# A change to a kernel

A Trainium2 kernel in raw Bass. Each change is traced through the code before it is run; then its result is given, and at the end why.

## The inputs

From the reference program:

~~~python
D_MODEL = 1024
BATCH = 1
SEQ = 128
DEPTH = 2
DEC_BATCH = 1
DEC_SEQ = 512
PAST_LEN = 128
GRID_W = 64
N_MIXERS = 4
DEEPNORM_ALPHA = (2.0 * DEPTH) ** 0.25
DEEPNORM_BETA = (8.0 * DEPTH) ** -0.25
ADA_CHUNKS = 6
NORM_EPS = 1e-5
M_HEADS = 4
M_DK = 128
M_DV = 256
M_CHUNK = 64
M_FGATE_BIAS = 3.0
G_HEADS = 4
G_DK = 128
G_DV = 256
G_GATE_RANK = 16
G_GATE_NORM = 16.0
G_CHUNK = 32
NA_HEADS = 16
NA_HD = 64
NA_ROWS = 8
NA_COLS = 16
NA_BAND = 2 * NA_COLS
NA_NCB = GRID_W // NA_COLS
MLA_HEADS = 16
MLA_Q_LORA = 512
MLA_KV_LORA = 256
MLA_NOPE = 64
MLA_ROPE = 32
MLA_VD = 64
ROPE_BASE = 10000.0
Q_BLOCK = 128
PEER_HEADS = 8
PEER_NKEYS = 128
PEER_EXPERTS = PEER_NKEYS * PEER_NKEYS
PEER_KDIM = 256
PEER_HALF = PEER_KDIM // 2
PEER_TOPK = 16
PEER_TBLOCK = 128
kernel_name = 'hybrid_diffusion_trunk_step'
~~~

The reference program's inputs, by name, type and shape:

~~~text
x_prompt: float32 [1, 128, 1024]
x_sample: float32 [1, 512, 1024]
c: float32 [1, 1024]
c_ctx: float32 [1024]
state_mlstm_C: float32 [1, 2, 4, 128, 256]
state_mlstm_n: float32 [1, 2, 4, 128]
state_mlstm_m: float32 [1, 2, 4]
state_gla_S: float32 [1, 2, 4, 128, 256]
cache_na_k: float32 [1, 128, 16, 64]
cache_na_v: float32 [1, 128, 16, 64]
cache_mla_ckv: float32 [1, 128, 256]
cache_mla_kpe: float32 [1, 128, 32]
ada_w: float32 [2, 1024, 6144]
ada_b: float32 [2, 6144]
ln_mix_g: float32 [2, 1024]
ln_mix_b: float32 [2, 1024]
ln_ffn_g: float32 [2, 1024]
ln_ffn_b: float32 [2, 1024]
mlstm_w_in: float32 [1024, 3088]
mlstm_b_gate: float32 [16]
mlstm_norm_w: float32 [1024]
mlstm_w_out: float32 [1024, 1024]
gla_w_in: float32 [1024, 3104]
gla_w_gate2: float32 [2, 16, 512]
gla_b_gate2: float32 [2, 512]
gla_norm_w: float32 [256]
gla_w_out: float32 [1024, 1024]
na_w_in: float32 [1024, 3072]
na_rpb: float32 [16, 15, 31]
na_w_out: float32 [1024, 1024]
mla_w_in: float32 [1024, 800]
mla_q_norm: float32 [512]
mla_w_qup: float32 [512, 1536]
mla_kv_norm: float32 [256]
mla_w_kvup: float32 [256, 2048]
mla_w_out: float32 [1024, 1024]
peer_w_q: float32 [2, 1024, 2048]
peer_subkeys: float32 [2, 8, 2, 128, 128]
peer_u: float32 [2, 16384, 1024]
peer_v: float32 [2, 16384, 1024]
~~~

## The kernel

This version passes the check below. Parts that the changes do not touch are left out, as marked.

~~~python
from contextlib import ExitStack
import numpy as np
import concourse.bass as bass
from concourse import mybir
F32 = mybir.dt.float32
U32 = mybir.dt.uint32
ALU = mybir.AluOpType
ACT = mybir.ActivationFunctionType
AX = mybir.AxisListType
P = 128
D = 1024
KD = D // P
HALF = 512
SEQ, DEC_SEQ = 128, 512
NT = (SEQ + DEC_SEQ) // P
LAYERS = 2
CHUNKS = 6
ALPHA = (2.0 * LAYERS) ** 0.25
EPS = 1e-5
NH, DK, DV = 4, 128, 256
HV = NH * DV
NP_ = 2 * NH * DK + 2 * HV
NG = NP_ // HALF
NEG = -1.0e30
EH, TOPK, NKEYS = 8, 16, 128
# ... lines 26 to 28 left out
NB, BL = 4, 32
RING = 8
def constants():
    i, j = np.arange(P)[:, None], np.arange(P)[None, :]
    parts = {
# ... lines 34 to 43 left out
    at, where = 0, {}
# ... lines 45 to 50 left out
def allocate(nc, ctx, const_cols):
    m = Mem()
    def sb(name, shape, dt=F32):
        return ctx.enter_context(nc.sbuf_tensor(name, shape, dt))
    m.X = sb("X", [P, NT, D])
    m.mod = sb("mod", [P, 3, 2, D])
    m.lnw = sb("lnw", [P, 2, D])
    m.cst = sb("cst", [P, const_cols])
    m.big = sb("big", [P, 2 * RING * D])
    m.wrk = sb("wrk", [P, 14336])
    m.W = m.wrk[:, 0:8192].rearrange("p (s k n) -> p s k n", s=2, k=KD)
    m.hT = m.wrk[:, 8192:13312].rearrange("p (t k n) -> p t k n", t=NT, k=KD)
    m.H = m.wrk[:, 8192:13312].rearrange("p (t n) -> p t n", t=NT)
    m.y = sb("y", [P, D])
    m.yT = sb("yT", [P, KD, P])
    m.proj = m.big[:, 0:NT * NP_].rearrange("p (t n) -> p t n", t=NT)
    m.gates = sb("gates", [P, NT, 32])
    m.stat = sb("stat", [P, 64])
    m.scr = sb("scr", [P, 512])
    m.qk = sb("qk", [P, 4 * HALF])
    m.hot = sb("hot", [P, 2 * TOPK * TOPK])
    m.qhT = sb("qhT", [P, 2, 2 * P])
    m.route_gate = sb("route_gate", [P, NT * EH * TOPK])
    m.ps = ctx.enter_context(nc.psum_tensor("ps", [P, 8, HALF], F32))
    m.diag = sb("diag", [P, D])
    m.silu_c = m.diag[:, 0:32 * KD].rearrange("p (k c) -> p k c", k=KD)
    return m
class Stage:
    def __init__(self, nc, name):
        self.nc, self.name, self.sems, self.ctx = nc, name, [], ExitStack()
    def sem(self, name):
        self.sems.append(self.nc.alloc_semaphore(f"{self.name}_{name}"))
        return self.sems[-1]
    def block(self):
        return self.ctx.enter_context(self.nc.Block())
    def __enter__(self):
        return self
    def __exit__(self, *failed):
        self.ctx.__exit__(*failed)
# ... lines 90 to 153 stand in the diff
            act.activation(ex, cv, ACT.Exp, scale=-1.0).then_inc(c_step, 1)
        @block.vector
        def _(dve):
            dve.memset(cs, 0.0).then_inc(cleared, 1)
            dve.memset(bias, 0.0).then_inc(cleared, 1)
            dve.wait_ge(c_step, 1)
            dve.tensor_scalar(ex, ex, 1.0, None, ALU.add).then_inc(c_step, 1)
            dve.wait_ge(c_step, 2)
            dve.reciprocal(ex, ex).then_inc(c_step, 1)
            dve.wait_ge(c_step, 3)
# ... lines 164 to 175 stand in the diff
    gate = (ACT.Sigmoid, ACT.Silu)[layer]
    w = w_in.rearrange("(k p) n -> p k n", p=P)
    BANKS = 5
    with Stage(nc, f"proj{layer}") as st:
        w_full = [st.sem("w_full0"), st.sem("w_full1")]
        rows_in = [st.sem("rows_in_prompt"), st.sem("rows_in_latents")]
        wg_full, ps_full, ps_read, modulated, transposed, copied = (
            st.sem(n) for n in ("wg_full", "ps_full", "ps_read", "modulated", "transposed", "copied"))
        wg = m.yT[:].rearrange("p k n -> p (k n)")[:, 0:KD * 32].rearrange("p (k g) -> p k g", k=KD)[:, :, 0:G]
        block = st.block()
        @block.sync
        def _(sp):
            for c in range(2):
                for n in (1, 0):
                    row = a["rows"][layer, c, n * D:(n + 1) * D]
                    sp.dma_start(m.mod[:, n, c, :], row.partition_broadcast(P)).then_inc(rows_in[c], 16)
            def load(it, first):
                for s in range(2):
                    if not first:
                        sp.wait_ge(ps_full, (it * 2 + s - 1) * NT)
                    sp.dma_start(m.W[:, s], w[:, :, bass.ds((it * 2 + s) * HALF, HALF)]).then_inc(w_full[s], 16)
            load(0, True)
            sp.dma_start(wg, w[:, :, NP_:NP_ + G]).then_inc(wg_full, 16)
            with sp.Fori(1, NG // 2) as it:
                load(it, False)
        @block.vector
        def _(dve):
            for t in range(NT):
                c = min(t, 1)
                if t < 2:
                    dve.wait_ge(rows_in[c], 32)
                if t > 0:
                    dve.wait_ge(transposed, t)
                dve.scalar_tensor_tensor(out=m.y[:], in0=m.mod[:, 1, c, :], scalar=1.0, in1=m.X[:, t, :], op0=ALU.add,
                                         op1=ALU.mult).then_inc(modulated, 1)
                dve.wait_ge(modulated, t * 2 + 1)
                dve.tensor_tensor(m.y[:], m.y[:], m.mod[:, 0, c, :], ALU.add).then_inc(modulated, 1)
        @block.tensor
        def _(pe):
            def transpose(t):
                pe.wait_ge(modulated, t * 2 + 2)
                if t > 0:
                    pe.wait_ge(copied, t)
                for k in range(KD):
                    tr = pe.transpose(m.ps[:, 5 + k // 4, (k % 4) * P:(k % 4 + 1) * P], m.y[:, k * P:(k + 1) * P],
                                      m.ident)
                tr.then_inc(transposed, 1)
            def products(it, first):
                for s in range(2):
                    pe.wait_ge(w_full[s], it * 16 + 16)
                    for t in range(NT):
                        u = s * NT + t
                        if first and s == 0:
                            if t < NT - 1:
                                transpose(t + 1)
                            pe.wait_ge(copied, t + 1)
                        if not first or u >= BANKS:
                            pe.wait_ge(ps_read, it * 2 * NT + u - BANKS + 1)
                        for k in range(KD):
                            mm = pe.matmul(m.ps[:, u % BANKS, :], m.hT[:, t, k, :], m.W[:, s, k, :],
                                           start=k == 0, stop=k == KD - 1)
                        mm.then_inc(ps_full, 1)
# ... lines 238 to 242 left out
            for t in range(NT):
                for k in range(KD):
                    mm = pe.matmul(m.ps[:, 7, t * G:(t + 1) * G], m.hT[:, t, k, :], wg[:, k, :],
# ... lines 246 to 248 left out
        def _(act):
            def read(it, func, copies=()):
                for s in range(2):
                    for t in range(NT):
                        u = s * NT + t
                        if s == 0 and t + 1 in copies:
                            copy(t + 1)
                        act.wait_ge(ps_full, it * 2 * NT + u + 1)
                        act.activation(m.proj[:, t, bass.ds((it * 2 + s) * HALF, HALF)],
                                       m.ps[:, u % BANKS, :], func).then_inc(ps_read, 1)
            def copy(t):
                act.wait_ge(transposed, t + 1)
                act.copy(m.hT[:, t, :, :].rearrange("p k n -> p (k n)"),
                         m.ps[:, 5:7, :].rearrange("p b n -> p (b n)")).then_inc(copied, 1)
            copy(0)
            read(0, ACT.Copy, range(1, NT))
            with act.Fori(1, NG // 2 - 1) as it:
                read(it, ACT.Copy)
            read(NG // 2 - 1, gate)
            act.wait_ge(ps_full, NG * NT + 1)
            act.copy(m.gates[:, :, 0:G], m.ps[:, 7, 0:NT * G].rearrange("p (t g) -> p t g", t=NT)).then_inc(ps_read, 1)
def view_constants(m, where):
    view = lambda name: m.cst[:, where[name][0]:where[name][0] + where[name][1]]
    m.ident = view("ident")
# ... lines 273 to 281 left out
    m.first = view("first")
# ... lines 283 to 287 left out
        self.sem, self.steps = sem, steps.split()
    def at(self, i, step):
        return i * len(self.steps) + self.steps.index(step) + 1
def is_first(i):
    return isinstance(i, int) and i == 0
# ... lines 293 to 296 left out
def mlstm_scan(nc, m, a):
    FW, BW = 0, 1
    base = [m.wrk[:, 0:8192], m.mod[:].rearrange("p a c n -> p (a c n)")]
    at = [0]
    def part(n):
        at[0] += n
        return [b[:, at[0] - n:at[0]] for b in base]
    qk, qT, kT, E, ST, kw, qs, qsT = part(2 * HALF), *(part(HALF) for _ in range(7))
    C = part(NH * DV)
# ... lines 306 to 315 left out
    G = m.gates[:, :, 0:16].rearrange("p t (d k h) -> p d k t h", d=2, k=2)
# ... lines 317 to 319 left out
    bank = lambda d, j: m.ps[:, 4 * d + j, :]
# ... lines 321 to 323 left out
    with Stage(nc, "mlstm") as st:
# ... lines 325 to 332 left out
        pre, cleared, stored, state_in, gate_in, m_swapped = (
            st.sem(n) for n in ("pre", "cleared", "stored", "state_in", "gate_in", "m_swapped"))
        block = st.block()
        @block.sync
        def _(sp):
            sp.dma_start(bg, a["mlstm_b_gate"].partition_broadcast(P)).then_inc(gate_in, 16)
            for d in range(2):
                sp.dma_start(m_in[d], a["state_mlstm_m"][0, d].partition_broadcast(P)).then_inc(gate_in, 16)
            sp.wait_ge(m_swapped, 4)
            with nc.allow_non_contiguous_dma(reason="normaliser rows of 4 bytes"):
                for d in range(2):
                    sp.wait_ge(dve_[d].sem, dve_[d].at(0, "n_new"))
                    sp.dma_start(a["new_C"][0, d].rearrange("h k v -> k h v"), heads(C[d])).then_inc(stored, 16)
                    sp.dma_start(a["new_n"][0, d].rearrange("h k -> k h"), n_st[d]).then_inc(stored, 16)
                    sp.dma_start(a["new_m"][0, d:d + 1], m_out[d][0:1, :]).then_inc(stored, 16)
                sp.wait_ge(stored, 96)
                for d in range(2):
                    sp.dma_start(heads(C[d]), a["state_mlstm_C"][0, d].rearrange("h k v -> k h v")).then_inc(state_in, 16)
                    sp.dma_start(n_st[d], a["state_mlstm_n"][0, d].rearrange("h k -> k h")).then_inc(state_in, 16)
        @block.gpsimd
        def _(pool):
            def round_(i):
                for d, t in enumerate(tiles_of(pool, i)):
                    if not isinstance(i, int):
                        pool.wait_ge(pe_[d].sem, pe_[d].at(i - 1, "tk"))
                    pool.tensor_copy(qk[d], m.proj[:, t, 0:2 * HALF]).then_inc(pool_[d].sem, 1)
            round_(0)
            for d in range(2):
                pool.memset(mprev[d], 0.0).then_inc(cleared, 1)
                pool.memset(C[d], 0.0).then_inc(cleared, 1)
                pool.memset(n_st[d], 0.0).then_inc(cleared, 1)
            pool.memset(m.H, 0.0).then_inc(cleared, 1)
            with pool.Fori(1, NT) as i:
                round_(i)
# ... lines 367 to 408 left out
                    pe.wait_ge(ahead_dve[d].sem, ahead_dve[d].at(i, "diag"))
# ... lines 410 to 414 left out
                    pe.wait_ge(pool_[d].sem, pool_[d].at(i, "qk"))
# ... lines 416 to 477 left out
        def _(dve):
# ... lines 479 to 498 left out
            def round_(i, at_end=False):
                first = is_first(i)
# ... lines 501 to 504 left out
                    dve.wait_ge(ahead_pe[d].sem, ahead_pe[d].at(i, "rows"))
# ... lines 506 to 596 left out
def layer_norm(nc, dve, m, order, act_order, i, y, out, ready, passed, rows=None):
    stats, mv, rs = m.stat[:, 0:12], m.stat[:, 12:14], m.stat[:, 14:15]
    own = lambda step: dve.wait_ge(order.sem, order.at(i, step))
    rows = m.lnw if rows is None else rows
    if ready is not None:
        own(ready)
    for h in range(2):
        dve.bn_stats(stats[:, 6 * h:6 * h + 6], y[:, h * HALF:(h + 1) * HALF]).then_inc(order.sem, 1)
    own("st1")
    dve.sem_inc(passed, 1)
    dve.bn_aggr(mv, stats).then_inc(order.sem, 1)
    own("mv")
    dve.tensor_scalar(rs, mv[:, 1:2], EPS, None, ALU.add).then_inc(order.sem, 1)
# ... lines 610 to 614 left out
    dve.tensor_tensor(y, y, rows[:, 0, :], ALU.mult).then_inc(order.sem, 1)
    own("gained")
    dve.tensor_tensor(out, y, rows[:, 1, :], ALU.add).then_inc(order.sem, 1)
def layer_norm_sqrt(act, m, order, act_order, i):
    act.wait_ge(order.sem, order.at(i, "eps"))
    act.activation(m.stat[:, 14:15], m.stat[:, 14:15], ACT.Sqrt).then_inc(act_order.sem, 1)
def mixer_output(nc, m, a, layer):
    w = a[("mlstm_w_out", "gla_w_out")[layer]].rearrange("(k p) n -> p k n", p=P)
    norm_w = a[("mlstm_norm_w", "gla_norm_w")[layer]]
    W = m.wrk[:, 0:KD * D].rearrange("p (k n) -> p k n", k=KD)
    nw = m.qk[:, 0:D]
    z = m.big[:, NT * NP_:NT * NP_ + D]
# ... lines 627 to 643 stand in the diff
        head_act, rest_act = Order(st.sem("head_act"), "sqrt"), Order(st.sem("rest_act"), "sqrt")
# ... lines 645 to 653 stand in the diff
            for h in range(HV // norm_w.shape[0]):
                s = norm_w.shape[0]
                sp.dma_start(nw[:, h * s:(h + 1) * s], norm_w.partition_broadcast(P)).then_inc(norm_loaded, 16)
            sp.dma_start(W[:, :, 0:HALF], w[:, :, 0:HALF]).then_inc(w_loaded[0], 16)
            load_rows(sp, m, a, layer, 0, (2,), "mix", loaded)
            sp.dma_start(W[:, :, HALF:D], w[:, :, HALF:D]).then_inc(w_loaded[1], 16)
            for n in (1, 0):
# ... lines 661 to 692 stand in the diff
                    pe.wait_ge(copied, t)
                for k in range(KD):
                    tr = pe.transpose(m.ps[:, k // 4, (k % 4) * P:(k % 4 + 1) * P], m.y[:, k * P:(k + 1) * P], m.ident)
                tr.then_inc(transposed, 1)
                if not first:
                    pe.wait_ge(rest.sem, rest.at(t - 1, "scaled"))
                pe.wait_ge(copied, t + 1)
                for n in range(2):
                    if first:
                        pe.wait_ge(w_loaded[n], 16)
                    for k in range(KD):
                        mm = pe.matmul(m.ps[:, 2 + n, :], m.yT[:, k, :], W[:, k, n * HALF:(n + 1) * HALF],
# ... lines 705 to 727 stand in the diff
                act.wait_ge(head.sem, head.at(t, "eps"))
                act.activation(var, var, ACT.Sqrt).then_inc(head_act.sem, 1)
            def evacuate(t):
                act.wait_ge(transposed, t + 1)
                if not is_first(t):
                    act.wait_ge(product, t)
                act.copy(m.yT[:].rearrange("p k n -> p (k n)"), m.ps[:, 0:2, :].rearrange("p b n -> p (b n)"))\
                    .then_inc(copied, 1)
            sqrt_head(0)
            evacuate(0)
            with act.Fori(1, NT) as t:
# ... lines 739 to 742 left out
        @block.vector
        def _(dve):
            def head_norm(t):
# ... lines 746 to 750 left out
                dve.sem_inc(passed, 1)
# ... lines 752 to 756 left out
                dve.scalar_tensor_tensor(out=var, in0=var, scalar=float(layer == 1), in1=mv[:, :, 1], op0=ALU.mult,
                                         op1=ALU.add).then_inc(head.sem, 1)
                own("ms")
                dve.tensor_scalar(var, var, EPS, None, ALU.add).then_inc(head.sem, 1)
# ... lines 761 to 765 left out
                for h in range(NH):
                    y = m.y[:, h * DV:(h + 1) * DV]
                    if layer == 0:
                        ins = dve.tensor_scalar(y, hh(h), mv[:, h, 0:1], var[:, h:h + 1], ALU.subtract, ALU.mult)
                    else:
                        ins = dve.tensor_scalar(y, hh(h), var[:, h:h + 1], None, ALU.mult)
                    ins.then_inc(head.sem, 1)
                own("n3")
                if is_first(t):
# ... lines 775 to 777 left out
                dve.tensor_tensor(m.y[:], m.y[:], m.proj[:, t, 4 * HALF:6 * HALF], ALU.mult).then_inc(head.sem, 1)
            def residual(t, c):
                dve.wait_ge(product, t + 1)
                if not is_first(t):
                    dve.wait_ge(rest.sem, rest.at(t - 1, "done"))
                dve.tensor_tensor(z, m.ps[:, 2:4, :].rearrange("p b n -> p (b n)"), m.mod[:, 2, c, :],
                                  ALU.mult).then_inc(rest.sem, 1)
                dve.wait_ge(rest.sem, rest.at(t, "scaled"))
# ... lines 786 to 811 stand in the diff
            row = a["rows"][layer, c, (first + n) * D:(first + n + 1) * D]
            sp.dma_start(m.mod[:, n, c, :], row.partition_broadcast(P)).then_inc(sem, 16)
    for n, name in enumerate(("g", "b")):
        sp.dma_start((m.lnw if rows is None else rows)[:, n, :], a[f"ln_{ln}_{name}"][layer].partition_broadcast(P)).then_inc(sem, 16)
def gla_scan(nc, m, a):
    base = [m.wrk[:, 0:8192], m.mod[:].rearrange("p a c n -> p (a c n)")]
    at = [0]
    def part(n):
        at[0] += n
        return [b[:, at[0] - n:at[0]] for b in base]
    KB = part(NB * HALF)
    qT, kT, la, bcS, full, ql, kl, A = (part(HALF) for _ in range(8))
    AT = qT
    S = [m.wrk[:, 7168:8192], m.wrk[:, 13312:14336]]
    x = [m.hot[:], m.qhT[:].rearrange("p a n -> p (a n)")]
    g16 = [m.scr[:, 16 * d:16 * d + 16] for d in range(2)]
    decay = [m.scr[:, 32 + 4 * d:36 + 4 * d] for d in range(2)]
    gT = [m.y[0:RANK, P * d:P * (d + 1)] for d in range(2)]
    w2 = [m.yT[:].rearrange("p k n -> p (k n)")[0:RANK, HALF * d:HALF * (d + 1)] for d in range(2)]
    bg = [m.big[:, NT * NP_ + HALF * d:NT * NP_ + HALF * (d + 1)] for d in range(2)]
    qk = [m.qk[:, 0:2 * HALF], m.qk[:, 2 * HALF:4 * HALF]]
    heads = lambda v: v.rearrange("p (h n) -> p h n", h=NH)
    blocks = lambda v: v.rearrange("p (h b n) -> p h b n", h=NH, b=NB)
    cumulate, rest16, causal = [m.le16, m.ge16], [m.gt16, m.lt16], [m.ge, m.le]
    final = [P - 1, 0]
    bank = lambda d, j: m.ps[:, 4 * d + j, :]
# ... lines 838 to 845 left out
    with Stage(nc, "gla") as st:
# ... lines 847 to 853 left out
        cleared, stored, state_in, loaded = (st.sem(n) for n in ("cleared", "stored", "state_in", "loaded"))
        block = st.block()
        @block.sync
        def _(sp):
            for d in range(2):
                sp.dma_start(w2[d], a["gla_w_gate2"][d]).then_inc(loaded, 16)
                sp.dma_start(bg[d], a["gla_b_gate2"][d].partition_broadcast(P)).then_inc(loaded, 16)
            for d in range(2):
                sp.wait_ge(dve_[d].sem, dve_[d].at(0, "S3"))
                sp.dma_start(a["new_S"][0, d].rearrange("h k v -> k h v"), heads(S[d])).then_inc(stored, 16)
            sp.wait_ge(stored, 32)
            for d in range(2):
                sp.dma_start(heads(S[d]), a["state_gla_S"][0, d].rearrange("h k v -> k h v")).then_inc(state_in, 16)
        @block.gpsimd
        def _(pool):
            def round_(i):
                for d, t in enumerate(tiles_of(pool, i)):
                    if not is_first(i):
                        pool.wait_ge(pe_[d].sem, pe_[d].at(i - 1, "tk"))
                    pool.tensor_copy(qk[d], m.proj[:, t, 0:2 * HALF]).then_inc(pool_[d].sem, 1)
            round_(0)
            for d in range(2):
                pool.memset(KB[d], 0.0).then_inc(cleared, 1)
                pool.memset(S[d], 0.0).then_inc(cleared, 1)
            pool.memset(m.H, 0.0).then_inc(cleared, 1)
            with pool.Fori(1, NT) as i:
                round_(i)
        @block.scalar
        def _(act):
# ... lines 883 to 937 left out
        def _(pe):
# ... lines 939 to 943 left out
            def gates(i):
# ... lines 945 to 947 left out
            def round_(i, last=False):
                tiles = tiles_of(pe, i)
                for d in range(2):
                    pe.wait_ge(pool_[d].sem, pool_[d].at(i, "qk"))
                    if not is_first(i):
                        pe.wait_ge(dve_[d].sem, dve_[d].at(i - 1, "S3"))
                    for n in range(2):
                        for h in range(NH):
                            tr = pe.transpose(bank(d, n)[:, h * P:(h + 1) * P],
                                              qk[d][:, n * HALF + h * P:n * HALF + (h + 1) * P], m.ident)
                        tr.then_inc(pe_[d].sem, 1)
                for d in range(2):
                    pe.wait_ge(gate_dve[d].sem, gate_dve[d].at(i, "la"))
                    for h in range(NH):
                        mm = pe.matmul(bank(d, 2)[:, h * P:(h + 1) * P], la[d][:, h * P:(h + 1) * P], cumulate[d],
# ... lines 963 to 1016 left out
                    dve.wait_ge(gate_pe[d].sem, gate_pe[d].at(i, "gates"))
# ... lines 1018 to 1093 left out
def peer(nc, m, a, layer):
    RU = RV = 8
    TURN = 2 * NT
# ... lines 1097 to 1101 left out
    at = [0]
    def part(n, buf=m.wrk):
        at[0] += n
        return buf[:, at[0] - n:at[0]]
    flat = lambda x: x.rearrange("p a n -> p (a n)")
# ... lines 1107 to 1112 left out
    rows = [m.big[:, r * D:(r + 1) * D] for r in range(12)] + [m.mod[:, n, c, :] for n in range(2) for c in range(2)]
    ring_u, ring_v = rows[0:RU], rows[RU:RU + RV]
    xT = [m.big[:, (12 + t) * D:(13 + t) * D].rearrange("p (k n) -> p k n", k=KD) for t in range(NT - 1)] + [m.yT[:]]
    diag = [x[:, r * P:(r + 1) * P] for x in (m.y, m.diag) for r in range(KD)]
    at[0] = 0
    small = lambda n: part(n, m.qk)
    expert = [small(TOPK).bitcast(U32) for _ in range(TURN)]
    gates = [m.route_gate[:, q * TOPK:(q + 1) * TOPK] for q in range(TURN)]
# ... lines 1121 to 1131 left out
    hot = m.hot[:]
# ... lines 1133 to 1138 left out
    with Stage(nc, f"peer{layer}") as st:
# ... lines 1140 to 1148 left out
        stored = st.sem("stored")
        w_full = [st.sem("w_full0"), st.sem("w_full1")]
        landed_u = [st.sem(f"landed_u{r}") for r in range(RU)]
        landed_v = [st.sem(f"landed_v{r}") for r in range(RV)]
        rows_in, sk_in, used_u, used_v, diagonals, summed, xT_done, xT_copied, passed, gather_passed, shown = (
            st.sem(n) for n in ("rows_in", "sk_in", "used_u", "used_v", "diagonals", "summed", "xT_done",
                                "xT_copied", "passed", "gather_passed", "shown"))
        block = st.block()
# ... lines 1157 to 1172 left out
                    sp.wait_ge(fin.sem, fin.at(t, "done"))
# ... lines 1174 to 1177 left out
            def transpose(t):
                pe.wait_ge(prep.sem, prep.at(t, "shifted"))
                if t >= 2:
                    pe.wait_ge(xT_copied, t - 1)
                for k in range(KD):
                    tr = pe.transpose(m.ps[:, 6 * (t % 2) + k // 4, (k % 4) * P:(k % 4 + 1) * P],
                                      xm[t][:, k * P:(k + 1) * P], m.ident)
                tr.then_inc(xT_done, 1)
# ... lines 1186 to 1266 left out
                act.wait_ge(gelu.sem, gelu.at(G, "weight"))
# ... lines 1268 to 1341 left out
        def _(dve):
# ... lines 1343 to 1461 left out
                    dve.wait_ge(fin.sem, fin.at(t - 1, "done"))
                layer_norm(nc, dve, m, fin, fin_act, t, m.X[:, t, :], m.X[:, t, :], None, passed, ln_rows)
            def period(n, q, dots, routed, sums, ended=False):
                G, b = n * TURN + q, q % 2
# ... lines 1466 to 1482 left out
            for r in range(TOPK):
                dot(0, 0, r)
                route_piece(1, 1, r)
                if r % 3 == 0 and r < 3 * NT:
                    t = r // 3
                    dve.wait_ge(prep.sem, prep.at(t, "scaled"))
                    dve.tensor_scalar(m.X[:, t, :], m.X[:, t, :], ALPHA, None, ALU.mult).then_inc(summed, 1)
            dve.wait_ge(rows_in, 16 * 4)
            period(0, 0, True, True, False)
            with dve.Fori(0, TURNS - 1) as n:
                for q in range(1, TURN + 1):
                    period(n, q, True, True, q % 2 == 0)
            for q in range(1, TURN):
                period(TURNS - 1, q, q + 1 < TURN, q + 2 < TURN, q % 2 == 0, True)
            add_sums(TURNS - 1, TURN - 1)
            finish(NT - 1)
def trunk(nc, a, const_cols, where):
    a = dict(a, rows=nc.dram_tensor("modulation_rows", (LAYERS, 2, CHUNKS * D), F32).ap())
    with ExitStack() as ctx:
        m = allocate(nc, ctx, const_cols)
# ... lines 1503 to 1510 stand in the diff
_PLAIN = ["x_prompt", "x_sample", "state_mlstm_C", "state_mlstm_n", "state_mlstm_m", "state_gla_S", "ada_w", "ada_b",
          "ln_mix_g", "ln_mix_b", "ln_ffn_g", "ln_ffn_b", "mlstm_w_in", "mlstm_b_gate", "mlstm_norm_w", "mlstm_w_out",
          "gla_w_in", "gla_w_gate2", "gla_b_gate2", "gla_norm_w", "gla_w_out", "peer_w_q", "peer_u", "peer_v"]
_OUTS = {"y_prompt": (1, SEQ, D), "y_sample": (1, DEC_SEQ, D), "new_C": (1, 2, NH, DK, DV), "new_n": (1, 2, NH, DK),
         "new_m": (1, 2, NH), "new_S": (1, 2, NH, DK, DV)}
def kernel(**inputs):
    import numpy as _np
    import concourse.bacc as _bacc
# ... lines 1519 to 1522 left out
    host["c2"] = cond.reshape(KD, P, 2).transpose(1, 0, 2).reshape(P, 2 * KD)
    host["subkeysT"] = _np.asarray(inputs["peer_subkeys"]).transpose(0, 4, 1, 2, 3).reshape(LAYERS, P, EH, 2 * NKEYS)
    host["cst"], where = constants()
# ... lines 1526 to 1531 left out
    for name, shape in _OUTS.items():
# ... lines 1533 to 1536 left out
~~~

## The check

Each version is built for the chip and then run in the instruction-level simulator with its race detector on. The run must end, and the outputs must be finite and agree with the reference within bounds. A version can fail by a data race, a semaphore race, a deadlock, NaN or inf, wrong values, a read of memory that it has not written, or a refusal by the build. The simulator fills memory that was never written with NaN and refuses most reads of bytes that still belong to an earlier tile.

## Change 1, to the kernel above

~~~diff
--- before.py
+++ after.py
@@ -90,64 +90,57 @@
         if failed[0] is None:
             self.nc.clear_and_free_semaphores(self.sems)
             self.nc.all_engine_barrier()
-def modulation_rows(nc, m, a, layer):
-    NGRP = CHUNKS * D // HALF
-    w = a["ada_w"][layer].rearrange("(k p) n -> p k n", p=P)
-    with Stage(nc, f"mod{layer}") as st:
-        w_full = [st.sem("w_full0"), st.sem("w_full1")]
-        ps_full, row_done, c_loaded, c_step, stored, stream_in, cleared, bias_in = (
-            st.sem(n) for n in ("ps_full", "row_done", "c_loaded", "c_step", "stored", "stream_in", "cleared", "bias_in"))
-        rows = m.big[:, 0:NGRP * P]
-        bias = m.big[:, NGRP * P:2 * NGRP * P]
+FIRST = 2 * D // HALF
+CHUNK_GROUPS = CHUNKS * D // HALF
+def row_blocks(row):
+    return row.rearrange("(g b n) -> b g n", b=4, n=P)
+def at_blocks(x, c):
+    return x[c:P:32, :].rearrange("b (g n) -> b g n", n=P)
+def first_rows(nc, m, a):
+    w = a["ada_w"][0].rearrange("(k p) n -> p k n", p=P)
+    w_in = a["mlstm_w_in"].rearrange("(k p) n -> p k n", p=P)
+    with Stage(nc, "rows") as st:
+        w_full = [st.sem(f"w_full{g}") for g in range(FIRST)]
+        ps_full, row_done, c_loaded, c_step, stored, stream_in, cleared, bias_in, next_in = (
+            st.sem(n) for n in ("ps_full", "row_done", "c_loaded", "c_step", "stored", "stream_in", "cleared",
+                                "bias_in", "next_in"))
+        slot = [m.big[:, g * KD * HALF:(g + 1) * KD * HALF].rearrange("p (k n) -> p k n", k=KD) for g in range(FIRST)]
+        rows = m.scr[:, 0:FIRST * P]
+        bias = m.hot[:, 0:FIRST * P]
         cv = m.yT[:, 0, 0:2 * KD]
         ex = m.yT[:, 0, 2 * KD:4 * KD]
         cs = m.silu_c
         pairs = lambda x: x.rearrange("p (k c) -> p k c", k=KD)
-        blocks = lambda row: row.rearrange("(g b n) -> b g n", b=4, n=P)
-        at_blocks = lambda x, c: x[c:P:32, :].rearrange("b (g n) -> b g n", n=P)
         block = st.block()
         @block.sync
         def _(sp):
             sp.dma_start(cv, a["c2"]).then_inc(c_loaded, 16)
-            def load(it, first):
-                for s in range(2):
-                    g = it * 2 + s
-                    if not first:
-                        sp.wait_ge(ps_full, g - 1)
-                    sp.dma_start(m.W[:, s], w[:, :, bass.ds(g * HALF, HALF)]).then_inc(w_full[s], 16)
-            load(0, True)
+            for g in range(FIRST):
+                sp.dma_start(slot[g], w[:, :, g * HALF:(g + 1) * HALF]).then_inc(w_full[g], 16)
             sp.wait_ge(cleared, 2)
             for c in range(2):
-                sp.dma_start(at_blocks(bias, c), blocks(a["ada_b"][layer])).then_inc(bias_in, 16)
-            with sp.Fori(1, NGRP // 2) as it:
-                load(it, False)
-            if layer == 0:
-                sp.dma_start(m.cst[:], a["cst"]).then_inc(stream_in, 16)
-                sp.dma_start(m.X[:, 0, :], a["x_prompt"][0]).then_inc(stream_in, 16)
-                sp.dma_start(m.X[:, 1:NT, :], a["x_sample"][0].rearrange("(t p) d -> p t d", p=P))\
-                    .then_inc(stream_in, 16)
-            sp.wait_ge(row_done, NGRP)
+                sp.dma_start(at_blocks(bias, c), row_blocks(a["ada_b"][0, 0:2 * D])).then_inc(bias_in, 16)
+            sp.dma_start(m.cst[:], a["cst"]).then_inc(stream_in, 16)
+            sp.dma_start(m.X[:, 0, :], a["x_prompt"][0]).then_inc(stream_in, 16)
+            sp.dma_start(m.X[:, 1:NT, :], a["x_sample"][0].rearrange("(t p) d -> p t d", p=P)).then_inc(stream_in, 16)
+            for s in range(2):
+                sp.dma_start(m.W[:, s], w_in[:, :, s * HALF:(s + 1) * HALF]).then_inc(next_in, 16)
+            sp.wait_ge(row_done, FIRST)
             for c in range(2):
-                sp.dma_start(blocks(a["rows"][layer, c]), at_blocks(rows, c)).then_inc(stored, 16)
+                sp.dma_start(row_blocks(a["rows"][0, c, 0:2 * D]), at_blocks(rows, c)).then_inc(stored, 16)
             sp.wait_ge(stored, 16 * 2)
             sp.wait_ge(stream_in, 48)
+            sp.wait_ge(next_in, 32)
         @block.tensor
         def _(pe):
             pe.wait_ge(c_step, 4)
-            def products(it, first):
-                for s in range(2):
-                    g = it * 2 + s
-                    pe.wait_ge(w_full[s], it * 16 + 16)
-                    if not first:
-                        pe.wait_ge(row_done, g - 1)
-                    for k in range(KD):
-                        for b in range(4):
-                            mm = pe.matmul(m.ps[32 * b:32 * b + 32, s, 0:P], cs[:, k, :],
-                                           m.W[:, s, k, b * P:(b + 1) * P], start=k == 0, stop=k == KD - 1)
-                    mm.then_inc(ps_full, 1)
-            products(0, True)
-            with pe.Fori(1, NGRP // 2) as it:
-                products(it, False)
+            for g in range(FIRST):
+                pe.wait_ge(w_full[g], 16)
+                for k in range(KD):
+                    for b in range(4):
+                        mm = pe.matmul(m.ps[32 * b:32 * b + 32, g, 0:P], cs[:, k, :], slot[g][:, k, b * P:(b + 1) * P],
+                                       start=k == 0, stop=k == KD - 1)
+                mm.then_inc(ps_full, 1)
         @block.scalar
         def _(act):
             act.wait_ge(c_loaded, 16)
@@ -164,12 +157,220 @@
             dve.wait_ge(cleared, 2)
             dve.tensor_tensor(cs[:, :, 0:2], pairs(ex), pairs(cv), ALU.mult).then_inc(c_step, 1)
             dve.wait_ge(bias_in, 16 * 2)
-            with dve.Fori(0, NGRP // 2) as it:
+            for g in range(FIRST):
+                dve.wait_ge(ps_full, g + 1)
+                dve.tensor_tensor(rows[:, g * P:(g + 1) * P], m.ps[:, g, 0:P], bias[:, g * P:(g + 1) * P],
+                                  ALU.add).then_inc(row_done, 1)
+def project_and_rows(nc, m, a):
+    G = a["mlstm_w_in"].shape[1] - NP_
+    w = a["mlstm_w_in"].rearrange("(k p) n -> p k n", p=P)
+    BANKS, ROW_BANK, ROW_BANKS = 5, 5, 2
+    flat = lambda x: x.rearrange("p a n -> p (a n)")
+    wg = flat(m.yT[:])[:, 0:KD * 32].rearrange("p (k g) -> p k g", k=KD)[:, :, 0:G]
+    tasks = [(0, g) for g in range(FIRST, CHUNK_GROUPS)] + [(1, g) for g in range(CHUNK_GROUPS)]
+    TASKS = len(tasks)
+    KV, KH, SLOTS = 6, 3, 3
+    ada = [a["ada_w"][layer].rearrange("(k p) n -> p k n", p=P) for layer in range(LAYERS)]
+    lnw, mod2 = flat(m.lnw[:]), flat(m.mod[:, 2])
+    slot = [x[:, 0:KH * HALF].rearrange("p (k n) -> p k n", k=KH) for x in (lnw, m.qk, mod2)]
+    direct = [[lnw[:, KH * HALF:], m.qk[:, KH * HALF:]], [m.y[:, 0:HALF], m.y[:, HALF:D]]]
+    acc = [mod2[:, KH * HALF:], m.qhT[:].rearrange("p a n -> p (a n)")]
+    pick = m.diag[:, 32 * KD:32 * KD + 64].rearrange("p (c n) -> p c n", c=2)
+    row_parts = [(m.big[:, 15360:16384], 0, 8), (flat(m.yT[:])[:, 256:1024], 8, 6), (m.scr[:], 14, 4),
+                 (m.hot[:, 0:256], 18, 2)]
+    bias_parts = [(m.wrk[:, 13312:14336], 0, 8), (m.route_gate[:], 8, 5), (m.diag[:, 384:1024], 13, 5),
+                  (m.hot[:, 256:512], 18, 2)]
+    def at(parts, j):
+        for x, first, n in parts:
+            if first <= j < first + n:
+                return x[:, (j - first) * P:(j - first + 1) * P]
+    def spans(parts):
+        for x, first, n in parts:
+            layer, g = tasks[first]
+            yield x, layer, slice(g * HALF, (g + n) * HALF)
+    W_BEFORE = {2: 5, 3: 9, 4: 14, 5: 18}
+    after_unit = lambda j: -(-(34 + 8 * j) * 10 // 69)
+    with Stage(nc, "proj0") as st:
+        w_full = [st.sem("w_full0"), st.sem("w_full1")]
+        rows_in = [st.sem("rows_in_prompt"), st.sem("rows_in_latents")]
+        wg_full, ps_full, ps_read, modulated, transposed, copied = (
+            st.sem(n) for n in ("wg_full", "ps_full", "ps_read", "modulated", "transposed", "copied"))
+        slot_full = [st.sem(f"slot_full{s}") for s in range(SLOTS)]
+        direct_full = [st.sem(f"direct_full{s}") for s in range(2)]
+        slot_used, acc_done, row_full, row_done, cleared, bias_in, stored = (
+            st.sem(n) for n in ("slot_used", "acc_done", "row_full", "row_done", "cleared", "bias_in", "stored"))
+        block = st.block()
+        @block.sync
+        def _(sp):
+            for c in range(2):
+                for n in (1, 0):
+                    row = a["rows"][0, c, n * D:(n + 1) * D]
+                    sp.dma_start(m.mod[:, n, c, :], row.partition_broadcast(P)).then_inc(rows_in[c], 16)
+            sp.dma_start(wg, w[:, :, NP_:NP_ + G]).then_inc(wg_full, 16)
+            def load_w(g):
+                sp.wait_ge(ps_full, (g - 1) * NT)
+                sp.dma_start(m.W[:, g % 2], w[:, :, g * HALF:(g + 1) * HALF]).then_inc(w_full[g % 2], 16)
+            def load_rows_of(j):
+                layer, g = tasks[j]
+                cols = slice(g * HALF, (g + 1) * HALF)
+                for h in range(2):
+                    i = 2 * j + h
+                    if i >= SLOTS:
+                        sp.wait_ge(slot_used, i - SLOTS + 1)
+                    sp.dma_start(slot[i % SLOTS], ada[layer][:, KH * h:KH * (h + 1), cols])\
+                        .then_inc(slot_full[i % SLOTS], 16)
+                if j == 1:
+                    sp.wait_ge(modulated, NT * 2)
+                    sp.wait_ge(transposed, NT)
+                if j >= 2:
+                    sp.wait_ge(row_full, j - 1)
+                for e in range(2):
+                    sp.dma_start(direct[j % 2][e], ada[layer][:, KV + e, cols]).then_inc(direct_full[j % 2], 16)
+            load_rows_of(0)
+            sp.wait_ge(cleared, len(bias_parts))
+            for x, layer, cols in spans(bias_parts):
+                for c in range(2):
+                    sp.dma_start(at_blocks(x, c), row_blocks(a["ada_b"][layer, cols])).then_inc(bias_in, 16)
+            for j in range(1, TASKS):
+                for g in range(2, NG):
+                    if W_BEFORE[g] == j:
+                        load_w(g)
+                load_rows_of(j)
+            sp.wait_ge(row_done, TASKS)
+            for x, layer, cols in spans(row_parts):
+                for c in range(2):
+                    sp.dma_start(row_blocks(a["rows"][layer, c, cols]), at_blocks(x, c)).then_inc(stored, 16)
+            sp.wait_ge(stored, 16 * 2 * len(row_parts))
+        @block.gpsimd
+        def _(pool):
+            for x, first, n in bias_parts:
+                pool.memset(x, 0.0).then_inc(cleared, 1)
+        @block.vector
+        def _(dve):
+            for t in range(NT):
+                c = min(t, 1)
+                if t < 2:
+                    dve.wait_ge(rows_in[c], 32)
+                if t > 0:
+                    dve.wait_ge(transposed, t)
+                dve.scalar_tensor_tensor(out=m.y[:], in0=m.mod[:, 1, c, :], scalar=1.0, in1=m.X[:, t, :], op0=ALU.add,
+                                         op1=ALU.mult).then_inc(modulated, 1)
+                dve.wait_ge(modulated, t * 2 + 1)
+                dve.tensor_tensor(m.y[:], m.y[:], m.mod[:, 0, c, :], ALU.add).then_inc(modulated, 1)
+            dve.memset(pick, 0.0).then_inc(cleared, 1)
+            dve.wait_ge(cleared, len(bias_parts) + 1)
+            for c in range(2):
+                dve.memset(pick[:, c, c:c + 1], 1.0).then_inc(cleared, 1)
+            def accumulate(j):
+                if j >= 1:
+                    dve.wait_ge(row_full, j)
+                for k in range(KV):
+                    i = 2 * j + k // KH
+                    if k % KH == 0:
+                        dve.wait_ge(slot_full[i % SLOTS], (i // SLOTS + 1) * 16)
+                    for c in range(2):
+                        part, weight = slot[i % SLOTS][:, k % KH, :], m.silu_c[:, k, c:c + 1]
+                        if k == 0:
+                            ins = dve.tensor_scalar(acc[c], part, weight, None, ALU.mult)
+                        else:
+                            dve.wait_ge(acc_done, (j * KV + k - 1) * 2 + c + 1)
+                            ins = dve.scalar_tensor_tensor(out=acc[c], in0=part, scalar=weight, in1=acc[c],
+                                                           op0=ALU.mult, op1=ALU.add)
+                        ins.then_inc(acc_done, 1)
+                    if k % KH == KH - 1:
+                        dve.wait_ge(acc_done, (j * KV + k + 1) * 2)
+                        dve.sem_inc(slot_used, 1)
+            def add_bias(j):
+                dve.wait_ge(row_full, j + 1)
+                if j == 0:
+                    dve.wait_ge(bias_in, 16 * 2 * len(bias_parts))
+                dve.tensor_tensor(at(row_parts, j), m.ps[:, ROW_BANK + j % ROW_BANKS, 0:P], at(bias_parts, j),
+                                  ALU.add).then_inc(row_done, 1)
+            for j in range(TASKS):
+                accumulate(j)
+                if j >= 1:
+                    add_bias(j - 1)
+            add_bias(TASKS - 1)
+        @block.tensor
+        def _(pe):
+            def transpose(t):
+                pe.wait_ge(modulated, t * 2 + 2)
+                if t > 0:
+                    pe.wait_ge(copied, t)
+                for k in range(KD):
+                    tr = pe.transpose(m.ps[:, 5 + k // 4, (k % 4) * P:(k % 4 + 1) * P], m.y[:, k * P:(k + 1) * P],
+                                      m.ident)
+                tr.then_inc(transposed, 1)
+            def row_sums(j):
+                bank = ROW_BANK + j % ROW_BANKS
+                pe.wait_ge(direct_full[j % 2], (j // 2 + 1) * 32)
+                if j >= ROW_BANKS:
+                    pe.wait_ge(row_done, j - ROW_BANKS + 1)
+                else:
+                    pe.wait_ge(copied, NT)
+                for e in range(2):
+                    for b in range(4):
+                        pe.matmul(m.ps[32 * b:32 * b + 32, bank, 0:P], m.silu_c[:, KV + e, :],
+                                  direct[j % 2][e][:, b * P:(b + 1) * P], start=e == 0, stop=False)
+                if j == 0:
+                    pe.wait_ge(cleared, len(bias_parts) + 3)
+                pe.wait_ge(acc_done, (j + 1) * KV * 2)
+                for c in range(2):
+                    for b in range(4):
+                        mm = pe.matmul(m.ps[32 * b:32 * b + 32, bank, 0:P], pick[:, c, :],
+                                       acc[c][:, b * P:(b + 1) * P], start=False, stop=c == 1)
+                mm.then_inc(row_full, 1)
+            def product(u):
+                g, t = u // NT, u % NT
+                if t == 0 and g >= 2:
+                    pe.wait_ge(w_full[g % 2], (g // 2) * 16)
+                if g == 0:
+                    if t < NT - 1:
+                        transpose(t + 1)
+                    pe.wait_ge(copied, t + 1)
+                if u >= BANKS:
+                    pe.wait_ge(ps_read, u - BANKS + 1)
+                for k in range(KD):
+                    mm = pe.matmul(m.ps[:, u % BANKS, :], m.hT[:, t, k, :], m.W[:, g % 2, k, :],
+                                   start=k == 0, stop=k == KD - 1)
+                mm.then_inc(ps_full, 1)
+            transpose(0)
+            done = 0
+            for u in range(NG * NT):
+                product(u)
+                while done < TASKS and after_unit(done) <= u:
+                    row_sums(done)
+                    done += 1
+            pe.wait_ge(wg_full, 16)
+            for t in range(NT):
+                for k in range(KD):
+                    mm = pe.matmul(m.ps[:, 7, t * G:(t + 1) * G], m.hT[:, t, k, :], wg[:, k, :],
+                                   start=k == 0, stop=k == KD - 1)
+            mm.then_inc(ps_full, 1)
+            while done < TASKS:
+                row_sums(done)
+                done += 1
+        @block.scalar
+        def _(act):
+            def read(it, func, copies=()):
                 for s in range(2):
-                    g = it * 2 + s
-                    dve.wait_ge(ps_full, g + 1)
-                    dve.tensor_tensor(rows[:, bass.ds(g * P, P)], m.ps[:, s, 0:P],
-                                      bias[:, bass.ds(g * P, P)], ALU.add).then_inc(row_done, 1)
+                    for t in range(NT):
+                        u = s * NT + t
+                        if s == 0 and t + 1 in copies:
+                            copy(t + 1)
+                        act.wait_ge(ps_full, it * 2 * NT + u + 1)
+                        act.activation(m.proj[:, t, bass.ds((it * 2 + s) * HALF, HALF)],
+                                       m.ps[:, u % BANKS, :], func).then_inc(ps_read, 1)
+            def copy(t):
+                act.wait_ge(transposed, t + 1)
+                act.copy(flat(m.hT[:, t]), flat(m.ps[:, 5:7, :])).then_inc(copied, 1)
+            copy(0)
+            read(0, ACT.Copy, range(1, NT))
+            with act.Fori(1, NG // 2 - 1) as it:
+                read(it, ACT.Copy)
+            read(NG // 2 - 1, ACT.Sigmoid)
+            act.wait_ge(ps_full, NG * NT + 1)
+            act.copy(m.gates[:, :, 0:G], m.ps[:, 7, 0:NT * G].rearrange("p (t g) -> p t g", t=NT)).then_inc(ps_read, 1)
 def project(nc, m, a, layer):
     w_in = a[("mlstm_w_in", "gla_w_in")[layer]]
     G = w_in.shape[1] - NP_
@@ -627,17 +828,6 @@
     st6 = m.stat[:, 16:40]
     mv = m.scr[:, 0:8].rearrange("p (h s) -> p h s", h=NH)
     var = m.scr[:, 8:12]
-    more = layer + 1 < LAYERS
-    SLOTS, PER_TILE, WIDTH = 3, 6, 2 * P
-    NB4 = WIDTH // 4
-    NGRP = CHUNKS * D // WIDTH
-    assert NGRP == PER_TILE * (NT - 1)
-    ada = a["ada_w"][min(layer + 1, LAYERS - 1)].rearrange("(k p) n -> p k n", p=P)
-    slot = [m.proj[:, s, 0:KD * WIDTH].rearrange("p (k n) -> p k n", k=KD) for s in range(SLOTS)]
-    rows, bias = (m.proj[:, SLOTS + n, 0:NGRP * NB4] for n in range(2))
-    blocks = lambda row: row.rearrange("(g b n) -> b g n", b=4, n=NB4)
-    at_blocks = lambda x, c: x[c:P:32, :].rearrange("b (g n) -> b g n", n=NB4)
-    row_ps = lambda q: m.ps[:, 4 + q // 2, (q % 2) * NB4:(q % 2 + 1) * NB4]
     with Stage(nc, f"out{layer}") as st:
         head = Order(st.sem("head"), "b0 b1 b2 b3 a0 a1 a2 a3 sq ms eps rstd n0 n1 n2 n3 weighed gated")
         rest = Order(st.sem("rest"), "scaled added " + NORM + " done")
@@ -645,9 +835,6 @@
         loaded, transposed, copied, product = (st.sem(n) for n in ("loaded", "transposed", "copied", "product"))
         passed, norm_loaded, next_in = (st.sem(n) for n in ("passed", "norm_loaded", "next_in"))
         w_loaded = [st.sem("w_loaded0"), st.sem("w_loaded1")]
-        slot_full = [st.sem(f"slot_full{s}") for s in range(SLOTS)]
-        cleared, bias_in, row_full, row_done, stored = (
-            st.sem(n) for n in ("cleared", "bias_in", "row_full", "row_done", "stored"))
         block = st.block()
         @block.sync
         def _(sp):
@@ -661,32 +848,11 @@
                 for c in range(2):
                     row = a["rows"][layer, c, (3 + n) * D:(4 + n) * D]
                     sp.dma_start(m.mod[:, n, c, :], row.partition_broadcast(P)).then_inc(next_in, 16)
-            if more:
-                def load(n):
-                    for s in range(SLOTS):
-                        g = n * SLOTS + s
-                        if not is_first(n):
-                            sp.wait_ge(row_full, g - SLOTS + 1)
-                        sp.dma_start(slot[s], ada[:, :, bass.ds(g * WIDTH, WIDTH)]).then_inc(slot_full[s], 16)
-                load(0)
-                sp.wait_ge(cleared, 1)
-                for c in range(2):
-                    sp.dma_start(at_blocks(bias, c), blocks(a["ada_b"][layer + 1])).then_inc(bias_in, 16)
-                with sp.Fori(1, NGRP // SLOTS) as n:
-                    load(n)
-                sp.wait_ge(row_done, NGRP // 2)
-                for c in range(2):
-                    sp.dma_start(blocks(a["rows"][layer + 1, c]), at_blocks(rows, c)).then_inc(stored, 16)
-                sp.wait_ge(stored, 16 * 2)
             sp.wait_ge(next_in, 64)
-        if more:
-            @block.gpsimd
-            def _(pool):
-                pool.memset(bias, 0.0).then_inc(cleared, 1)
         n_norm = HV // norm_w.shape[0]
         @block.tensor
         def _(pe):
-            def tile(t, rows_too):
+            def tile(t):
                 first = is_first(t)
                 pe.wait_ge(head.sem, head.at(t, "gated"))
                 if not first:
@@ -705,23 +871,9 @@
                                        start=k == 0, stop=k == KD - 1)
                     if n == 1:
                         mm.then_inc(product, 1)
-                    if rows_too:
-                        row_groups(t, n * PER_TILE // 2)
-            def row_groups(t, start):
-                for q in range(start, start + PER_TILE // 2):
-                    pe.wait_ge(slot_full[q % SLOTS], ((t - 1) * (PER_TILE // SLOTS) + q // SLOTS + 1) * 16)
-                    if not isinstance(t, int):
-                        pe.wait_ge(row_done, (t - 2) * (PER_TILE // 2) + q // 2 + 1)
-                    for k in range(KD):
-                        for b in range(4):
-                            mm = pe.matmul(row_ps(q)[32 * b:32 * b + 32, :], m.silu_c[:, k, :],
-                                           slot[q % SLOTS][:, k, b * NB4:(b + 1) * NB4], start=k == 0, stop=k == KD - 1)
-                    mm.then_inc(row_full, 1)
-            tile(0, False)
-            if more:
-                tile(1, True)
-            with pe.Fori(2 if more else 1, NT) as t:
-                tile(t, more)
+            tile(0)
+            with pe.Fori(1, NT) as t:
+                tile(t)
         @block.scalar
         def _(act):
             def sqrt_head(t):
@@ -786,26 +938,14 @@
                 dve.scalar_tensor_tensor(out=z, in0=m.X[:, t, :], scalar=ALPHA, in1=z, op0=ALU.mult,
                                          op1=ALU.add).then_inc(rest.sem, 1)
                 layer_norm(nc, dve, m, rest, rest_act, t, z, m.X[:, t, :], "added", passed)
-            def row_groups(t):
-                for q in range(0, PER_TILE, 2):
-                    g = (t - 1) * PER_TILE + q
-                    dve.wait_ge(row_full, g + 2)
-                    dve.tensor_tensor(rows[:, bass.ds(g * NB4, 2 * NB4)], m.ps[:, 4 + q // 2, 0:2 * NB4],
-                                      bias[:, bass.ds(g * NB4, 2 * NB4)], ALU.add).then_inc(row_done, 1)
             head_norm(0)
             head_norm(1)
             dve.wait_ge(loaded, 16 * 4)
             residual(0, 0)
-            if more:
-                dve.wait_ge(bias_in, 16 * 2)
             with dve.Fori(2, NT) as t:
                 head_norm(t)
                 residual(t - 1, 1)
-                if more:
-                    row_groups(t - 1)
             residual(NT - 1, 1)
-            if more:
-                row_groups(NT - 1)
 def load_rows(sp, m, a, layer, first, which, ln, sem, rows=None):
     for n in which:
         for c in range(2):
@@ -1503,8 +1643,10 @@
         view_constants(m, where)
         for layer in range(LAYERS):
             if layer == 0:
-                modulation_rows(nc, m, a, layer)
-            project(nc, m, a, layer)
+                first_rows(nc, m, a)
+                project_and_rows(nc, m, a)
+            else:
+                project(nc, m, a, layer)
             (mlstm_scan, gla_scan)[layer](nc, m, a)
             mixer_output(nc, m, a, layer)
             peer(nc, m, a, layer)
~~~

### Trace

1. Hunks in order.
 - `modulation_rows` becomes `first_rows`: 4 weight slots over `m.big`, rows in `m.scr`, bias in `m.hot`, PSUM banks 0-3, and a prefetch of `m.W` counted by `next_in`.
 - `project_and_rows` is new: layer 0's projection in banks 0-4, the other 20 row groups in banks 5-6, gates in bank 7. Its new semaphores include `slot_full`, `direct_full`, `slot_used`, `acc_done`, `row_full`, `row_done`, `cleared`, `bias_in` and `stored`.
 - `mixer_output` loses its row work on sync, gpsimd, tensor and vector.
 - `trunk` calls the new functions for layer 0.

2. `first_rows` sizes. `FIRST` = 2048/512 = 4, and each slot is 8*512 = 4096 columns, so four fill the 16384 of `m.big` exactly. Rows and bias are 512 columns each, which fits `scr` and `hot`. Each group has its own bank and semaphore, so no slot is reused. The bias DMA waits for `cleared` 2, and both increments come from the vector queue. The stage ends after `stored` 32, `stream_in` 48 and `next_in` 32, so `m.W` and the constants have landed.

3. Layout in `project_and_rows`. `m.proj` takes 5*3072 = 15360 columns; row part 0 takes 15360:16384. The row parts hold 8+6+4+2 = 20 groups and the bias parts 8+5+5+2 = 20. No span crosses a layer: 0..7 is layer 0, and 8, 13, 14 and 18 start inside layer 1. In `diag`, `silu_c` is 0:256, `pick` 256:320 and bias 384:1024. `hot` is split 0:256 and 256:512. `wg` uses `yT` 0:256 and rows 256:1024. `lnw`, `qk` and `mod2` each give 1536 columns to a slot and 512 to a direct or accumulator part. All disjoint.

4. Can a slot load overtake its reader? Load i waits `slot_used` i-2. For i=3 that is 1, posted after `acc_done` (0*6+2+1)*2 = 6, when k=0..2 for both columns are complete. The last load, i=39, waits 37 and its reader waits `slot_full[0]` 14*16 = 224. Direct load j waits `row_full` j-1, the end of task j-2. `direct[1]` is `m.y`; j=1 waits `modulated` 10 and `transposed` 5. Closed.

5. Same-engine accumulation on vector. At k=1, c=0 the wait is `acc_done` (0+0)*2+0+1 = 1, the producer of `acc[0]`; for c=1 it is 2. At j=1, k=0 the wait is `row_full` 1, after the PE has read both accumulators. Each read-after-write has its own semaphore wait.

6. PSUM. Tasks alternate banks 5 and 6; tasks 0 and 1 wait `copied` 5, which frees those banks from transposes. `row_sums(j)` for j>=2 waits `row_done` j-1, the read of task j-2. `start=e == 0` occurs once per quadrant b, and later matmuls add to it. The PSUM page puts the zero region at bank × written quadrants, so the four b groups are independent. `pick[:, c, :]` sums acc[c] over partitions into row c. The arithmetic is right.

7. Does the queue interleaving deadlock? `load_w(2)` precedes task 5's loads and waits `ps_full` 5. Unit 10 needs it. Loading task 4 needs `slot_used` 7 and `row_full` 3, so `row_sums(2)`: `after_unit(2)` = ceil(500/69) = 8, before unit 10. For g=3, loading task 8 needs `row_sums(6)`, at unit 12 < 15. For g=4, `row_sums(11)` at 18 < 20. For g=5, `row_sums(15)` at 23 < 25. In reverse, `load_w(5)` waits `ps_full` 20, and tasks through 17 are already loaded. The last task comes after unit 27. No cycle.

8. W reuse: `load_w(4)` waits 15, after every g=2 product; its reader waits `w_full[0]` 32. Groups 0 and 1 come from the previous stage. ACT's final wait of 31 matches 30 units plus the gate product. Closed.

9. Who increments `cleared`? Pool does `pool.memset(x, 0.0).then_inc(cleared, 1)` four times. Vector does `dve.memset(pick, 0.0).then_inc(cleared, 1)`, then waits 5, then adds two more, total 7. Vector's wait of 5 needs all of its own one plus Pool's four, and PE's wait of 7 is the full total; both are exact.

10. The sync queue has `sp.wait_ge(cleared, len(bias_parts))`, value 4. Question: does 4 mean Pool's four memsets? Only if vector's first increment cannot precede it. Before the `pick` memset vector waits `rows_in`, `transposed` 4 and its own `modulated`. None depends on Pool or on sync having passed this wait. `transposed` comes from PE, fed by vector and ACT. Thus three Pool increments plus vector's one also give 4. Pool normally finishes much earlier, but that is timing, not an order. The wait can be met by different increments.

11. Consequence: the bias DMA that follows could write `hot[:, 256:512]` while Pool's fourth memset is still unfinished. That is a data hazard behind the same ambiguous wait. The values on the usual timing would still be right.

12. `mixer_output`: the removed loads, memset, products and adds go together with their waits. `silu_c` is needed only before it now, and layer 1 rows are stored under `stored` 128 before `proj0` ends. `tile(0)` and the loop from 1 keep `product` counts. No remainder found.

13. Forecast: layout, slot counts and queue order all close. The one open point is `cleared` at 4, fed by two unordered engines. A race detector should report the semaphore ambiguity at that wait, ahead of the memory overlap it permits.

Verdict before the run: it fails with a semaphore race (chance of passing: 12 in 100).

### Result

The version failed with a semaphore race.

~~~text
SemaphoreRace: DVE (I-459) increments semaphore 119:proj0_cleared from 4 to 5 and is not ordered after SP (I-271)'s wait for it >= 4, which can be met by Pool (I-432) (incremented it to 1), Pool (I-433) (incremented it to 2), Pool (I-434) (incremented it to 3), Pool (I-435) (incremented it to 4) and also by Pool (I-432) (incremented it to 1), Pool (I-433) (incremented it to 2), Pool (I-434) (incremented it to 3) and this update: on hardware the wait may pass after either.
~~~

## Trying a fix

Step 10 found it: SP (I-271) waits `cleared` >= 4, and DVE (I-459), the `pick` memset, can replace Pool (I-435) as the fourth increment. A separate `picked` semaphore leaves `cleared` to Pool alone, without delaying the bias loads until `pick` is cleared.

~~~diff
--- before.py
+++ after.py
@@ -198,6 +198,7 @@
         slot_full = [st.sem(f"slot_full{s}") for s in range(SLOTS)]
         direct_full = [st.sem(f"direct_full{s}") for s in range(2)]
-        slot_used, acc_done, row_full, row_done, cleared, bias_in, stored = (
-            st.sem(n) for n in ("slot_used", "acc_done", "row_full", "row_done", "cleared", "bias_in", "stored"))
+        slot_used, acc_done, row_full, row_done, cleared, picked, bias_in, stored = (
+            st.sem(n) for n in ("slot_used", "acc_done", "row_full", "row_done", "cleared", "picked", "bias_in",
+                                "stored"))
         block = st.block()
         @block.sync
@@ -258,8 +259,8 @@
                 dve.wait_ge(modulated, t * 2 + 1)
                 dve.tensor_tensor(m.y[:], m.y[:], m.mod[:, 0, c, :], ALU.add).then_inc(modulated, 1)
-            dve.memset(pick, 0.0).then_inc(cleared, 1)
-            dve.wait_ge(cleared, len(bias_parts) + 1)
+            dve.memset(pick, 0.0).then_inc(picked, 1)
+            dve.wait_ge(picked, 1)
             for c in range(2):
-                dve.memset(pick[:, c, c:c + 1], 1.0).then_inc(cleared, 1)
+                dve.memset(pick[:, c, c:c + 1], 1.0).then_inc(picked, 1)
             def accumulate(j):
                 if j >= 1:
@@ -314,5 +315,5 @@
                                   direct[j % 2][e][:, b * P:(b + 1) * P], start=e == 0, stop=False)
                 if j == 0:
-                    pe.wait_ge(cleared, len(bias_parts) + 3)
+                    pe.wait_ge(picked, 3)
                 pe.wait_ge(acc_done, (j + 1) * KV * 2)
                 for c in range(2):
~~~

`cleared` now ends at Pool's 4, so SP's wait counts every memset. `picked` ends at 3: vector waits 1 before it overwrites `pick`, and PE waits 3. Bias data still reaches vector through `bias_in`. The stage gains one semaphore and no buffer. The remaining risk is a second race or wrong values in the long new pipeline, hidden until now; the printed slot and bank counts close. Chance of passing: 85 in 100.

The patched version passed the check.

The patched version passed, so the race at SP's wait is gone and no second fault showed in the simulator; it was not run on a chip. This is a cure: `cleared` now comes from Pool alone, and SP's bias DMAs follow all four memsets. It gives up no overlap and no part of the change. The printed `cleared` of `first_rows` is raised by vector alone and needs no mending.

## Why change 1 failed

The rule is that of a wait for at least a count: an increment it did not count, if it can stand in for one that it counted, is safe only when ordered after the wait or after the increments it counted. Before the change, `mixer_output` awaited a `cleared` that one Pool memset raised, and `modulation_rows` awaited one that vector alone raised.

A chip could be harmed: SP could start the bias DMAs while Pool's last memset is unfinished, and zeros could land over bias values. The Trainium skill's architecture overview says that engines synchronize only through semaphores.

The trace in hindsight. The forecast was right. Step 10 decided it, after step 9 listed who raises `cleared`; both hold. Step 11's hazard on `hot[:, 256:512]` follows from the same wait; the message does not report it, and the patched version lacks it because vector no longer raises `cleared`. The failing run settled neither the queue order of step 7 nor the values. The patched version changes only the semaphore, and its pass shows that in the simulator the stage ends and the outputs agree. The deciding steps did not rest on left-out lines.

To carry over. When a semaphore is awaited at less than its final total, list every increment and check whether one that is ordered neither after the wait nor after the increments it counts can stand in for an intended one.
